# A change to a kernel

A Trainium2 kernel in Tile. Each change is traced through the code before it is run; then its result is given, and at the end why.

## The inputs

From the reference program:

~~~python
D_MODEL = 1024
BATCH = 1
SEQ = 2048
DEPTH = 2
DEC_BATCH = 1
DEC_SEQ = 512
PAST_LEN = 128
GLA_HEADS = 4
GLA_DK = 128
GLA_DV = 128
GLA_KW = GLA_HEADS * GLA_DK
GLA_WIDTH = GLA_HEADS * GLA_DV
GLA_RANK = 16
GLA_TAU = 16.0
GLA_CHUNK = 64
SWA_HEADS = 8
SWA_KV_HEADS = 2
SWA_GROUP = SWA_HEADS // SWA_KV_HEADS
SWA_HD = 64
SWA_WIDTH = SWA_HEADS * SWA_HD
SWA_KVW = SWA_KV_HEADS * SWA_HD
WINDOW = 128
BLOCK = 128
REL_BUCKETS = 32
REL_MAX_DIST = 128
CONV_WIDTH = D_MODEL
CONV_K = 3
DN_ALPHA = (2 * DEPTH) ** 0.25
DN_BETA = (8 * DEPTH) ** -0.25
LN_EPS = 1e-5
NORM_EPS = 1e-6
N_EVEN = (DEPTH + 1) // 2
N_ODD = DEPTH // 2
EVEN_SPLITS = (GLA_KW, GLA_KW, GLA_WIDTH, GLA_WIDTH, 2 * GLA_RANK, SWA_WIDTH, SWA_KVW, SWA_KVW, SWA_WIDTH)
EVEN_IN = sum(EVEN_SPLITS)
EVEN_MIX = GLA_WIDTH + SWA_WIDTH
ODD_IN = 4 * CONV_WIDTH
kernel_name = "hybrid_gla_swa_shortconv_encoder"
_drawn_inputs = setup_inputs
def setup_inputs(seed: int = 0) -> dict:
    key = jax.random.key(seed)
    ks = jax.random.split(key, 20)
    nrm = lambda k, shape, s: jax.random.normal(k, shape, jnp.float32) * s
    return {
        "x_prompt": nrm(ks[0], (BATCH, SEQ, D_MODEL), 1.0),
        "x_sample": nrm(ks[1], (DEC_BATCH, DEC_SEQ, D_MODEL), 1.0),
        "w_in_even": nrm(ks[2], (N_EVEN, D_MODEL, EVEN_IN), D_MODEL ** -0.5),
        "gla_w_up_fwd": nrm(ks[3], (N_EVEN, GLA_RANK, GLA_KW), GLA_RANK ** -0.5),
        "gla_b_fwd": nrm(ks[4], (N_EVEN, GLA_KW), 0.01),
        "gla_w_up_bwd": nrm(ks[5], (N_EVEN, GLA_RANK, GLA_KW), GLA_RANK ** -0.5),
        "gla_b_bwd": nrm(ks[6], (N_EVEN, GLA_KW), 0.01),
        "gla_norm_g": 1.0 + nrm(ks[7], (N_EVEN, GLA_DV), 0.01),
        "swa_sink": nrm(ks[8], (N_EVEN, SWA_HEADS), 0.5),
        "rel_bias": nrm(ks[9], (REL_BUCKETS, SWA_HEADS), 0.5),
        "w_out_even": nrm(ks[10], (N_EVEN, EVEN_MIX, D_MODEL), EVEN_MIX ** -0.5 * DN_BETA),
        "w_in_odd": nrm(ks[11], (N_ODD, D_MODEL, ODD_IN), D_MODEL ** -0.5),
        "conv_w": nrm(ks[12], (N_ODD, CONV_K, CONV_WIDTH), CONV_K ** -0.5),
        "w_out_odd": nrm(ks[13], (N_ODD, CONV_WIDTH, D_MODEL), CONV_WIDTH ** -0.5 * DN_BETA),
        "ln_g": 1.0 + nrm(ks[14], (DEPTH, D_MODEL), 0.01),
        "ln_b": nrm(ks[15], (DEPTH, D_MODEL), 0.01),
    }
def setup_inputs(seed=0):
    import zlib
    import numpy as np
    out = dict(_drawn_inputs(seed))
    spreads = {}
    factors = {'gla_w_up_fwd': 4.976,
     'gla_b_fwd': 26.457,
     'gla_w_up_bwd': 4.897,
     'gla_b_bwd': 24.829,
     'gla_norm_g': 27.114,
     'swa_sink': 64.0,
     'rel_bias': 7.166,
     'ln_g': 3.842,
     'ln_b': 3.696}
    for name, (base, spread) in spreads.items():
        noise = np.random.default_rng([zlib.crc32(name.encode()), seed]).standard_normal(out[name].shape)
        drawn = base * np.exp(spread * noise) if base else spread * noise
        out[name] = jnp.asarray(drawn.astype(out[name].dtype))
    for name, factor in factors.items():
        out[name] = (out[name] * factor).astype(out[name].dtype)
    return out
~~~

## The kernel

This version passes the check below.

~~~python
import math
import numpy as np
import concourse.bass as bass
import concourse.bacc as bacc
import concourse.tile as tile
from concourse import mybir
from concourse.bass_utils import run_bass_kernel_spmd
F32 = mybir.dt.float32
F32R = mybir.dt.float32r
I32 = mybir.dt.int32
AF = mybir.ActivationFunctionType
ALU = mybir.AluOpType
PSUM = bass.MemoryType.PSUM
D = 1024
SEQ = 2048
DSEQ = 512
T = SEQ + DSEQ
NG = T // 512
NC = T // 128
ALPHA = 4.0 ** 0.25
LN_EPS = 1e-5
NORM_EPS = 1e-6
NEG = -1e30
LEVELS = (1, 2, 4, 8)
def make_layout(i):
    f = np.float32
    a = {}
    x = np.concatenate([np.asarray(i["x_prompt"])[0], np.asarray(i["x_sample"])[0]], 0)
    a["x"] = x
    a["xT"] = np.ascontiguousarray(x.reshape(NG, 512, 2, 4, 128).transpose(0, 2, 4, 3, 1))
    w = np.asarray(i["w_in_even"])[0]
    qa, ka, va, za, gd, qb, kb, vb, zb = np.split(w, np.cumsum([512, 512, 512, 512, 32, 512, 128, 128]), axis=1)
    zbp = zb.reshape(D, 2, 4, 64).transpose(0, 2, 1, 3).reshape(D, 512)
    ch = np.concatenate([ka, qa, kb, qb, za, zbp], 1)
    a["w_ch"] = np.ascontiguousarray(ch.reshape(8, 128, 21, 128).transpose(2, 1, 0, 3))
    tk = np.concatenate([va, vb, gd], 1)
    a["w_tok"] = np.ascontiguousarray(tk.reshape(4, 2, 128, 2, 336).transpose(3, 0, 2, 1, 4))
    for nm, wu, b, o in (("up_b", "gla_w_up_bwd", "gla_b_bwd", 16), ("up_f", "gla_w_up_fwd", "gla_b_fwd", 0)):
        s = np.zeros((128, 512), f)
        for r in range(3):
            s[32 * r + o:32 * r + o + 16] = np.asarray(i[wu])[0]
        s[96] = np.asarray(i[b])[0]
        s[97] = np.asarray(i[b])[0]
        a[nm] = s
    wo = np.asarray(i["w_out_even"])[0]
    wob = wo[512:].reshape(2, 4, 64, D).transpose(1, 0, 2, 3).reshape(512, D)
    wo = np.concatenate([wo[:512], wob], 0)
    lay_out = lambda m: np.ascontiguousarray(m.reshape(4, 2, 128, 2, 512).transpose(3, 0, 2, 1, 4))
    a["w_oe"] = lay_out(wo)
    bg, cg, h, z = np.split(np.asarray(i["w_in_odd"])[0], 4, axis=1)
    od = np.stack([m.reshape(8, 128, 8, 128).transpose(2, 1, 0, 3) for m in (z, cg, h, bg)], 1)
    a["w_od"] = np.ascontiguousarray(od)
    a["w_oo"] = lay_out(np.asarray(i["w_out_odd"])[0])
    a["conv"] = np.ascontiguousarray(np.asarray(i["conv_w"])[0].reshape(3, 8, 128).transpose(2, 1, 0))
    a["norm_g"] = np.asarray(i["gla_norm_g"])[0].reshape(128, 1)
    a["sink"] = np.ascontiguousarray(np.broadcast_to(np.asarray(i["swa_sink"])[0], (128, 8)))
    a["relb"] = np.asarray(i["rel_bias"])
    a["ln_g"] = np.asarray(i["ln_g"])
    a["ln_b"] = np.asarray(i["ln_b"])
    a["ident"] = np.eye(128, dtype=f)
    m = np.zeros((128, 4, 32), np.int32)
    j = np.arange(128)[:, None] % 32
    ii = np.arange(32)[None, :]
    for n, s in enumerate(LEVELS):
        m[:, n] = (j // (2 * s) == ii // (2 * s)) & (j // s != ii // s)
    a["lmask"] = m
    r = np.arange(512) - 255
    n = np.abs(r)
    large = 8 + (np.log(np.maximum(n, 1) / 8) / np.log(128 / 8) * 8).astype(np.int32)
    bucket = (r > 0) * 16 + np.where(n < 8, n, np.minimum(large, 15))
    oh = np.zeros((32, 512), f)
    ok = n <= 128
    oh[bucket[ok], np.arange(512)[ok]] = 1.0
    a["onehot"] = oh
    a["mline"] = np.ascontiguousarray(np.broadcast_to(np.where(ok, 0.0, NEG).astype(f), (8, 512)))
    hl = np.zeros((128, 2), f)
    hl[:64, 0] = 1.0
    hl[96, 0] = 1.0
    hl[64:96, 1] = 1.0
    hl[97, 1] = 1.0
    a["hl"] = hl
    return a
def mk(t, off, dims):
    b = t[:]
    return bass.AP(b.tensor, b.offset + off, [list(b.ap[0])] + [list(d) for d in dims])
class Urgent:
    def __init__(self, tc, engine):
        self.tc, self.engine = tc, engine
    def __getattr__(self, name):
        f = getattr(self.engine, name)
        def call(*a, **k):
            with self.tc.high_priority(1000000):
                return f(*a, **k)
        return call
class Engines:
    def __init__(self, tc, nc, tensor):
        self.tensor = Urgent(tc, nc.tensor) if tensor else nc.tensor
        self.vector, self.scalar, self.gpsimd, self.sync = (
            Urgent(tc, e) for e in (nc.vector, nc.scalar, nc.gpsimd, nc.sync))
class Trunk:
    def __init__(self, tc, nc, I, y_out, ctx):
        self.tc, self.nc, self.I, self.y_out = tc, nc, I, y_out
        self.dense = Engines(tc, nc, False)
        self.first = Engines(tc, nc, True)
        P = lambda name, bufs, **k: ctx.enter_context(tc.tile_pool(name=name, bufs=bufs, **k))
        self.const = P("const", 1)
        self.stp = P("stp", 8)
        self.wp = P("wp", 2)
        self.yp = P("yp", 4)
        self.e2 = P("e2p", 1)
        self.md = P("mdp", 5)
        self.mg = P("mgp", 5)
        self.ms = P("msp", 3)
        self.small = P("small", 3)
        self.acc = P("acc", 4, space=PSUM)
        self.psg = P("psg", 2, space=PSUM)
        self.pss = P("pss", 2, space=PSUM)
        dr = lambda n, s: nc.dram_tensor(n, s, F32, kind="Internal").ap()
        self.q_s = dr("q_s", (NC, 128, 512))
        self.k_s = dr("k_s", (NC, 128, 512))
        self.d_s = dr("d_s", (NC, 128, 2, 512))
        self.v_s = dr("v_s", (NC, 128, 512))
        self.ga_s = dr("ga_s", (NC, 128, 512))
        self.gb_s = dr("gb_s", (NC, 128, 512))
        self.qb_s = dr("qb_s", (NC, 64, 8, 128))
        self.kb_s = dr("kb_s", (64, 2, T))
        self.vb_s = dr("vb_s", (NC, 128, 128))
        self.sb_s = dr("sb_s", (NC, 128, 512))
        self.line_s = dr("line_s", (8, 512))
        self.bias_s = dr("bias_s", (8, 128, 512))
        self.up = None
        self.mix_s = dr("mix_s", (NG, 2, 128, 4, 512))
        self.x1_s = dr("x1_s", (T, D))
        self.sf = {}
    def pd(self, shape=(128, 512), dt=F32):
        return self.acc.tile(list(shape), dt, tag="acc", name="acc")
    def pg(self, shape=(128, 512), dt=F32):
        return self.psg.tile(list(shape), dt, tag="psg", name="psg")
    def pw(self, shape=(128, 512), dt=F32):
        return self.pss.tile(list(shape), dt, tag="pss", name="pss")
    def m2(self, shape=(128, 512), dt=F32):
        return self.md.tile(list(shape), dt, tag="md", name="md")
    def mG(self, shape=(128, 512), dt=F32):
        return self.mg.tile(list(shape), dt, tag="mg", name="mg")
    def mS(self, shape=(128, 512), dt=F32):
        return self.ms.tile(list(shape), dt, tag="ms", name="ms")
    def sm(self, shape, tag, dt=F32):
        return self.small.tile(list(shape), dt, tag=tag, name=tag)
    def weight(self, src, n=1024):
        nc = self.dense
        raw = self.wp.tile([128, 1024], F32, tag="ws", name="ws", bufs=3)[:, :n]
        nc.sync.dma_start(raw, src)
        hi = self.wp.tile([128, 1024], F32R, tag="wh", name="wh")[:, :n]
        lo = self.wp.tile([128, 1024], F32R, tag="wl", name="wl")[:, :n]
        nc.scalar.copy(hi, raw)
        nc.gpsimd.tensor_tensor(lo, raw, hi.bitcast(F32), op=ALU.subtract)
        return hi, lo
    def split(self, src, hi, lo):
        nc = self.dense
        r = self.m2()
        nc.sync.dma_start(r[:], src)
        nc.scalar.copy(hi, r[:])
        nc.vector.tensor_tensor(lo, r[:], hi.bitcast(F32), op=ALU.subtract)
    def dense_ch(self, src, xh, xl):
        nc = self.dense
        wh, wl = self.weight(src.rearrange("p k c -> p (k c)"))
        p = self.acc.tile([128, 512], F32, tag="acc", name="acc")
        for k in range(8):
            c = slice(k * 128, k * 128 + 128)
            nc.tensor.matmul(p[:], wh[:, c], xh(k), start=(k == 0), stop=False)
            nc.tensor.matmul(p[:], wh[:, c], xl(k), start=False, stop=False)
        for k in range(8):
            c = slice(k * 128, k * 128 + 128)
            nc.tensor.matmul(p[:], wl[:, c], xh(k), start=False, stop=(k == 7))
        return p
    def dense_tok(self, src, n, tiles):
        nc = self.dense
        out = []
        for i, t in enumerate(tiles):
            out.append(self.acc.tile([128, 512], F32, tag="acc", name="acc")[:, :n] if i < 4 else self.pw()[:, :n])
        for kc in range(4):
            wh, wl = self.weight(src[kc].rearrange("p k c -> p (k c)"), 2 * n)
            ks = [(2 * kc + kk, slice(kk * n, kk * n + n)) for kk in range(2)]
            def high(xh, xl, p):
                for k, c in ks:
                    nc.tensor.matmul(p, xh(k), wh[:, c], start=(k == 0), stop=False)
                    nc.tensor.matmul(p, xl(k), wh[:, c], start=False, stop=False)
            def low(xh, p):
                for k, c in ks:
                    nc.tensor.matmul(p, xh(k), wl[:, c], start=False, stop=(k == 7))
            for (xh, xl), p in zip(tiles, out):
                high(xh, xl, p)
                if kc == 3:
                    low(xh, p)
            if kc < 3:
                for (xh, xl), p in zip(tiles, out):
                    low(xh, p)
        return out
    def log_sig(self, z, out):
        nc = self.dense
        nc.scalar.activation(out, z, AF.Abs)
        nc.scalar.activation(out, out, AF.Exp, scale=-1.0)
        nc.scalar.activation(out, out, AF.Ln, bias=1.0)
        nc.vector.scalar_tensor_tensor(out, z, 0.0, out, op0=ALU.min, op1=ALU.subtract)
    def silu(self, z, out, g=None):
        nc = self.dense
        self.log_sig(z, out)
        nc.scalar.activation(out, out, AF.Exp)
        if g is None:
            nc.vector.tensor_tensor(out, z, out, op=ALU.mult)
        else:
            nc.vector.scalar_tensor_tensor(out, z, g, out, op0=ALU.mult, op1=ALU.mult)
    def rstd(self, nc, out, var, scale, eps):
        nc.scalar.activation(out, var, AF.Ln, scale=scale, bias=eps)
        nc.scalar.activation(out, out, AF.Exp, scale=-0.5)
    def load(self, n, shape, dt=F32):
        t = self.const.tile(list(shape), dt, name=n)
        self.nc.sync.dma_start(t[:], self.I[n])
        return t
    def setup(self):
        nc, I, c = self.nc, self.I, self.const
        nc.scalar.preload_act_table_set("natural_log_exp_and_others")
        load = self.load
        self.ident = load("ident", (128, 128))
        self.hl = load("hl", (128, 2))
        self.norm_g = load("norm_g", (128, 1))
        self.eps = c.tile([128, 2], F32, name="eps")
        nc.vector.memset(self.eps[:, 0:1], LN_EPS)
        nc.vector.memset(self.eps[:, 1:2], NORM_EPS)
        self.one = c.tile([128, 1], F32, name="one")
        nc.vector.memset(self.one[:], 1.0)
    def setup_up(self):
        nc, I = self.dense, self.I
        self.up = []
        for n in ("up_b", "up_f"):
            raw = self.mG()
            nc.sync.dma_start(raw[:], I[n])
            hi = self.mG(dt=F32R)
            nc.scalar.copy(hi[:], raw[:])
            lo = self.mG()
            nc.vector.tensor_tensor(lo[:], raw[:], hi[:].bitcast(F32), op=ALU.subtract)
            nc.vector.tensor_scalar(lo[:], lo[:], self.hl[:, 1:2], None, op0=ALU.mult)
            st = self.e2.tile([128, 512], F32R, tag="ln" + n[-1], name="ln" + n[-1])
            nc.vector.scalar_tensor_tensor(st[:], hi[:].bitcast(F32), self.hl[:, 0:1], lo[:], op0=ALU.mult, op1=ALU.add)
            self.up.append(st)
    def setup_late(self):
        nc, I, c = self.nc, self.I, self.const
        load = self.load
        self.lmask = load("lmask", (128, 4, 32), I32)
        self.conv = load("conv", (128, 8, 3))
        self.sink = load("sink", (128, 8))
        self.nsink = c.tile([128, 8], F32, name="nsink")
        nc.vector.tensor_scalar(self.nsink[:], self.sink[:], -1.0, None, op0=ALU.mult)
        self.lmask16 = load("m16", (128, 32), I32)
    def setup_bias(self):
        nc, I, c = self.nc, self.I, self.const
        oh = self.mS((32, 512))
        nc.sync.dma_start(oh[:], I["onehot"])
        ml = self.mS((8, 512))
        nc.sync.dma_start(ml[:], I["mline"])
        rb = c.tile([32, 8], F32, name="relb")
        nc.sync.dma_start(rb[:], I["relb"])
        p = self.pw()
        nc.tensor.matmul(p[:8], rb[:], oh[:], start=True, stop=True)
        line = self.mS((8, 512))
        nc.vector.tensor_tensor(line[:], p[:8], ml[:], op=ALU.add)
        nc.sync.dma_start(self.line_s, line[:])
        for h in range(8):
            rows = self.mS()
            nc.sync.dma_start(rows[:], self.line_s[h:h + 1].broadcast_to([128, 512]))
            nc.sync.dma_start(self.bias_s[h], rows[:])
        self.bias = c.tile([128, 8, 384], F32, name="bias")
        b = self.bias_s
        nc.sync.dma_start(self.bias[:], bass.AP(b.tensor, b.offset + 127, [[511, 128], [65536, 8], [1, 384]]))
    def e1(self, g):
        nc, I = self.dense, self.I
        xh, xl = [], []
        for hf in range(2):
            lo = self.stp.tile([128, 4, 512], F32R, tag="st", name="st")
            hi = self.stp.tile([128, 4, 512], F32R, tag="st", name="st")
            for k in range(4):
                self.split(I["xT"][g, hf, :, k], hi[:, k], lo[:, k])
            xh.append(hi)
            xl.append(lo)
        fh = lambda k: xh[k // 4][:, k % 4]
        fl = lambda k: xl[k // 4][:, k % 4]
        cs = slice(4 * g, 4 * g + 4)
        tiles = [((lambda k, t=t: fh(k)[:, t * 128:t * 128 + 128]), (lambda k, t=t: fl(k)[:, t * 128:t * 128 + 128]))
                 for t in range(4)]
        p0 = self.dense_tok(I["w_tok"][0], 336, tiles)
        for t in range(4):
            v = self.m2()
            nc.scalar.copy(v[:, :336], p0[t])
            nc.sync.dma_start(self.v_s[4 * g + t, :, :336], v[:, :336])
        p1 = self.dense_tok(I["w_tok"][1], 336, tiles)
        rs = []
        for t in range(4):
            r = self.m2()
            nc.vector.tensor_copy(r[:, :336], p1[t])
            nc.sync.dma_start(self.v_s[4 * g + t, :, 336:], r[:, :176])
            nc.sync.dma_start(self.vb_s[4 * g + t], r[:, 176:304])
            rs.append(r)
        pg = self.pd()
        for t in range(4):
            nc.tensor.transpose(pg[:32, t * 128:t * 128 + 128], rs[t][:, 304:336], self.ident[:])
        if self.up is None:
            self.setup_up()
        G = self.m2(dt=F32R)
        nc.scalar.copy(G[0:32], pg[:32])
        nc.vector.tensor_tensor(G[32:64], pg[:32], G[0:32].bitcast(F32), op=ALU.subtract)
        nc.scalar.copy(G[64:96], pg[:32])
        nc.scalar.copy(G[96:128], self.one[96:128].broadcast_to([32, 512]))
        def decay(d, h):
            p = self.pd()
            nc.tensor.matmul(p[:], self.up[d][:, h * 128:h * 128 + 128], G[:], start=True, stop=True)
            o = self.m2()
            self.log_sig(p[:], o[:])
            nc.scalar.activation(o[:], o[:], AF.Exp, scale=1.0 / 16.0)
            nc.sync.dma_start(self.d_s[cs, :, d, h * 128:h * 128 + 128].rearrange("c p t -> p c t"),
                              o[:].rearrange("p (c t) -> p c t", c=4))
        def put(dst, h, o):
            nc.sync.dma_start(dst[cs, :, h * 128:h * 128 + 128].rearrange("c p t -> p c t"),
                              o[:].rearrange("p (c t) -> p c t", c=4))
        W = I["w_ch"]
        for u in range(21):
            p = self.dense_ch(W[u], fh, fl)
            if u < 4:
                o = self.m2()
                nc.scalar.copy(o[:], p[:])
                put(self.k_s, u, o)
                decay(0, u)
            elif u < 8:
                o = self.m2()
                nc.scalar.activation(o[:], p[:], AF.Copy, scale=128.0 ** -0.5)
                put(self.q_s, u - 4, o)
                decay(1, u - 4)
            elif u == 8:
                o = self.m2()
                nc.scalar.copy(o[:], p[:])
                for kv in range(2):
                    nc.sync.dma_start(self.kb_s[:, kv, g * 512:g * 512 + 512], o[64 * kv:64 * kv + 64])
            elif u < 13:
                o = self.m2()
                nc.scalar.activation(o[:], p[:], AF.Copy, scale=0.125)
                for hh in range(2):
                    nc.sync.dma_start(self.qb_s[cs, :, 2 * (u - 9) + hh].rearrange("c p t -> p c t"),
                                      o[64 * hh:64 * hh + 64].rearrange("p (c t) -> p c t", c=4))
            else:
                o = self.m2()
                self.silu(p[:], o[:], self.norm_g[:, 0:1] if u < 17 else None)
                put(self.ga_s if u < 17 else self.gb_s, (u - 13) % 4, o)
    def bwd(self, c, first, S):
        nc = self.first
        a = self.mG((128, 4, 128))
        nc.vector.memset(a[:, :, 0:1], 1.0)
        nc.sync.dma_start(a[:, :, 1:128], self.d_s[c, :, 0].rearrange("p (h t) -> p h t", h=4)[:, :, 0:127])
        last = self.sm((128, 4, 1), "alast")
        nc.sync.dma_start(last[:], self.d_s[c, :, 0].rearrange("p (h t) -> p h t", h=4)[:, :, 127:128])
        kt = self.mG((128, 4, 128))
        nc.sync.dma_start(kt[:].rearrange("p h t -> p (h t)"), self.k_s[c])
        v = self.mG()
        nc.sync.dma_start(v[:], self.v_s[c])
        for h in range(4):
            nc.vector.tensor_tensor_scan(a[:, h], a[:, h], self.one[:].broadcast_to([128, 128]), 1.0,
                                         op0=ALU.mult, op1=ALU.min)
        nc.vector.tensor_tensor(kt[:], kt[:], a[:], op=ALU.mult)
        nc.vector.tensor_tensor(last[:], last[:], a[:, :, 127:128], op=ALU.mult)
        pt = self.pg((128, 4, 128))
        for h in range(4):
            nc.tensor.transpose(pt[:, h], kt[:, h], self.ident[:])
        kk = self.mG((128, 4, 128))
        nc.scalar.copy(kk[:], pt[:])
        pv = self.pg((128, 4, 128))
        for h in range(4):
            nc.tensor.matmul(pv[:, h], kk[:, h], v[:, h * 128:h * 128 + 128], start=True, stop=True)
        Sn = self.e2.tile([128, 4, 128], F32, tag="S", name="S", bufs=2)
        if S is None:
            nc.scalar.copy(Sn[:], pv[:])
        else:
            for h in range(4):
                nc.vector.scalar_tensor_tensor(Sn[:, h], S[:, h], last[:, h], pv[:, h], op0=ALU.mult, op1=ALU.add)
        nc.sync.dma_start(self.sb_s[c - 1], Sn[:].rearrange("p h t -> p (h t)"))
        return Sn
    def gla(self, c, first, last):
        nc, e2 = self.nc, self.e2
        QK = e2.tile([128, 4, 512], F32, tag="QK", name="QK")
        T1 = e2.tile([128, 2, 512], F32, tag="tA", name="tA")
        T2 = e2.tile([128, 2, 256], F32, tag="tB", name="tB")
        q = self.mG()
        nc.sync.dma_start(q[:], self.q_s[c])
        nc.sync.dma_start(T1[:], self.d_s[c])
        nc.sync.dma_start(QK[:, 3], self.k_s[c])
        nc.sync.dma_start(QK[:, 2], self.k_s[c])
        v = self.mG()
        nc.sync.dma_start(v[:], self.v_s[c])
        nc.vector.tensor_tensor(QK[:, 0:2], q[:].unsqueeze(1).broadcast_to([128, 2, 512]), T1[:], op=ALU.mult)
        def blocks(out, lhs, rhs):
            for h in range(4):
                for p in range(4):
                    o = h * 128 + 32 * p
                    nc.tensor.matmul(out[32 * p:32 * p + 32, h], lhs(o), rhs(o), start=True, stop=True,
                                     tile_position=(0, 32 * p))
        acmp = self.sm((128, 4, 32), "acmp")
        pd = self.pg((128, 4, 32))
        blocks(pd, lambda o: mk(QK, 1536 + o, [[1, 32]]), lambda o: mk(q, o, [[1, 32]]))
        nc.vector.tensor_copy(acmp[:], pd[:])
        cur, nxt = T1, T2
        base = None
        for li, s in enumerate((1, 2, 4, 8, 16, 32, 64)):
            n = 512 // s
            nb = 256 // s
            if s <= 16:
                if s == 1:
                    km, ko = QK, 1536
                else:
                    km, ko = self.mG(), 0
                    kd = km[:].rearrange("p (b two s) -> p b two s", two=2, s=s)
                    nc.scalar.copy(kd[:, :, 0], mk(QK, 1536, [[2 * s, nb], [1, s]]))
                    nc.scalar.copy(kd[:, :, 1], mk(QK, 1024 + s, [[2 * s, nb], [1, s]]))
                lhs = lambda o: mk(km, ko + o, [[1, 32]])
                rhs = lambda o: mk(QK, o, [[2 * s, 16 // s], [512 + s, 2], [1, s]])
                if s < 16:
                    pl = self.pg((128, 4, 32))
                    blocks(pl, lhs, rhs)
                    nc.vector.copy_predicated(acmp[:], self.lmask[:, li].unsqueeze(1).broadcast_to([128, 4, 32]), pl[:])
                else:
                    base = self.pg((128, 4, 128))
                    for h in range(4):
                        for p in range(4):
                            o = h * 128 + 32 * p
                            nc.tensor.matmul(base[32 * p:32 * p + 32, h, 32 * p:32 * p + 32], lhs(o), rhs(o),
                                             start=True, stop=True, tile_position=(0, 32 * p))
            else:
                for h in range(4):
                    for b in range(64 // s):
                        lo, hi = 2 * s * b, 2 * s * b + s
                        nc.tensor.matmul(base[lo:lo + s, h, hi:hi + s], mk(QK, 1536 + h * 128 + lo, [[1, s]]),
                                         mk(QK, 512 + h * 128 + hi, [[1, s]]), start=True, stop=True,
                                         tile_position=(0, lo))
                        nc.tensor.matmul(base[hi:hi + s, h, lo:lo + s], mk(QK, 1024 + h * 128 + hi, [[1, s]]),
                                         mk(QK, h * 128 + lo, [[1, s]]), start=True, stop=True,
                                         tile_position=(0, hi))
            tot = lambda off, step: mk(cur, off, [[2, nb], [step, 2], [0, s]])
            if s < 64:
                kk = mk(QK, 1024 + s, [[2 * s, nb], [512 - s, 2], [1, s]])
                nc.vector.tensor_tensor(kk, kk, tot(0, n + 1), op=ALU.mult)
            elif not last:
                kk = mk(QK, 1536, [[128, 4], [1, 64]])
                nc.vector.tensor_tensor(kk, kk, mk(cur, n + 1, [[2, 4], [0, 64]]), op=ALU.mult)
            qq = mk(QK, 0, [[2 * s, nb], [512 + s, 2], [1, s]])
            nc.vector.tensor_tensor(qq, qq, tot(1, n - 1), op=ALU.mult)
            if s < 64 or not last:
                nc.vector.tensor_tensor(mk(nxt, 0, [[1, n]]), mk(cur, 0, [[2, n]]), mk(cur, 1, [[2, n]]), op=ALU.mult)
            cur, nxt = nxt, cur
        A = self.mG((128, 4, 128))
        nc.scalar.copy(A[:], base[:])
        for p in range(4):
            r = slice(32 * p, 32 * p + 32)
            m = self.lmask16[r].unsqueeze(1).broadcast_to([32, 4, 32])
            nc.vector.copy_predicated(A[r, :, r], m, acmp[r])
        Sb = None
        if not last:
            Sb = self.mG((128, 4, 128))
            nc.sync.dma_start(Sb[:].rearrange("p h t -> p (h t)"), self.sb_s[c])
        Sf = self.sf.get("s") if not first else None
        po = self.pg((128, 4, 128))
        for h in range(4):
            hs = slice(h * 128, h * 128 + 128)
            mm = [(A[:, h], v[:, hs])]
            if Sf is not None:
                mm.append((QK[:, 1, hs], Sf[:, h]))
            if Sb is not None:
                mm.append((QK[:, 0, hs], Sb[:, h]))
            for i, (l, r) in enumerate(mm):
                nc.tensor.matmul(po[:, h], l, r, start=(i == 0), stop=(i == len(mm) - 1))
        if not last:
            pt = self.pg((128, 4, 128))
            for h in range(4):
                nc.tensor.transpose(pt[:, h], QK[:, 3, h * 128:h * 128 + 128], self.ident[:])
            kt = self.mG((128, 4, 128))
            nc.scalar.copy(kt[:], pt[:])
            pv = self.pg((128, 4, 128))
            for h in range(4):
                nc.tensor.matmul(pv[:, h], kt[:, h], v[:, h * 128:h * 128 + 128], start=True, stop=True)
            Sn = e2.tile([128, 4, 128], F32, tag="S", name="S", bufs=2)
            if Sf is None:
                nc.scalar.copy(Sn[:], pv[:])
            else:
                for h in range(4):
                    nc.vector.scalar_tensor_tensor(Sn[:, h], Sf[:, h], mk(cur, 4 + h, [[1, 1]]), pv[:, h],
                                                   op0=ALU.mult, op1=ALU.add)
            self.sf["s"] = Sn
        ss = self.sm((128, 4), "ss")
        on = self.mG((128, 4, 128))
        for h in range(4):
            nc.scalar.activation(on[:, h], po[:, h], AF.Square, accum_out=ss[:, h:h + 1])
        self.rstd(nc, ss[:], ss[:], 1.0 / 128.0, self.eps[:, 1:2])
        for h in range(4):
            nc.scalar.activation(on[:, h], po[:, h], AF.Copy, scale=ss[:, h:h + 1])
        pt = self.pg((128, 4, 128))
        for h in range(4):
            nc.tensor.transpose(pt[:, h], on[:, h], self.ident[:])
        ga = self.mG((128, 4, 128))
        nc.sync.dma_start(ga[:].rearrange("p h t -> p (h t)"), self.ga_s[c])
        nc.vector.tensor_tensor(ga[:], pt[:], ga[:], op=ALU.mult)
        t = (c % 4) * 128
        nc.sync.dma_start(self.mix_s[c // 4, 0, :, :, t:t + 128], ga[:])
    def swa(self, c, first, last):
        nc, e2 = self.nc, self.e2
        k0, k1 = (1 if first else 0), (2 if last else 3)
        nk = k1 - k0
        a, b = k0 * 128, k1 * 128
        t0 = (c - 1 + k0) * 128
        w = nk * 128
        Pt = e2.tile([128, 8, 384], F32, tag="P", name="P")
        raw = mk(Pt, 0, [[128, 8], [1, 128]])
        for x in range(2):
            nc.sync.dma_start(raw[64 * x:64 * x + 64], self.qb_s[c])
        kr = mk(Pt, 1024, [[w, 2], [1, w]])
        for x in range(2):
            nc.sync.dma_start(kr[64 * x:64 * x + 64], self.kb_s[:, :, t0:t0 + w])
        Q = e2.tile([128, 8, 128], F32R, tag="Q", name="Q")
        nc.scalar.copy(Q[:], raw)
        nc.vector.tensor_tensor(Q[64:128], raw[64:128], Q[64:128].bitcast(F32), op=ALU.subtract)
        K = [e2.tile([128, 2, 384], F32R, tag="K%d" % x, name="K%d" % x) for x in range(2)]
        nc.scalar.copy(K[0][:, :, :w], kr)
        nc.vector.tensor_tensor(K[1][:, :, :w], kr, K[0][:, :, :w].bitcast(F32), op=ALU.subtract)
        V = e2.tile([128, 3, 128], F32, tag="V", name="V")
        nc.sync.dma_start(V[:, :nk], self.vb_s[c - 1 + k0:c - 1 + k1].rearrange("b p d -> p b d"))
        mx = self.sm((128, 8), "mx")
        for h in range(8):
            p = self.pw()
            nc.tensor.matmul(p[:, :w], Q[:, h], K[0][:, h // 4, :w], start=True, stop=False)
            nc.tensor.matmul(p[:, :w], Q[:, h], K[1][:, h // 4, :w], start=False, stop=True)
            nc.vector.tensor_tensor_reduce(out=Pt[:, h, :w], in0=p[:, :w], in1=self.bias[:, h, a:b], scale=1.0,
                                           scalar=NEG, op0=ALU.add, op1=ALU.max, accum_out=mx[:, h:h + 1])
        nm = self.sm((128, 8), "nm")
        nc.vector.scalar_tensor_tensor(nm[:], mx[:], -1.0, self.nsink[:], op0=ALU.mult, op1=ALU.min)
        es = self.sm((128, 8), "es")
        nc.vector.tensor_tensor(es[:], self.sink[:], nm[:], op=ALU.add)
        nc.scalar.activation(es[:], es[:], AF.Exp)
        den = self.sm((128, 8), "den")
        for h in range(8):
            nc.scalar.activation(Pt[:, h, :w], Pt[:, h, :w], AF.Exp, bias=nm[:, h:h + 1], accum_out=den[:, h:h + 1])
        nc.vector.tensor_tensor(den[:], den[:], es[:], op=ALU.add)
        nc.vector.reciprocal(den[:], den[:])
        for h in range(8):
            nc.vector.tensor_scalar(Pt[:, h, :w], Pt[:, h, :w], den[:, h:h + 1], None, op0=ALU.mult)
        po = self.pw((128, 4, 128))
        for kb in range(nk):
            PT = []
            for kv in range(2):
                pt = self.pw((128, 4, 128))
                for gq in range(4):
                    nc.tensor.transpose(pt[:, gq], Pt[:, 4 * kv + gq, kb * 128:kb * 128 + 128], self.ident[:])
                ptb = self.mS((128, 4, 128))
                if kv == 0:
                    nc.scalar.copy(ptb[:], pt[:])
                else:
                    nc.vector.tensor_copy(ptb[:], pt[:])
                PT.append(ptb)
            for kv in range(2):
                nc.tensor.matmul(po[64 * kv:64 * kv + 64], V[:, kb, 64 * kv:64 * kv + 64], PT[kv][:],
                                 start=(kb == 0), stop=(kb == nk - 1), tile_position=(0, 64 * kv))
        gb = self.mS((128, 4, 128))
        nc.sync.dma_start(gb[:].rearrange("p h t -> p (h t)"), self.gb_s[c])
        nc.vector.tensor_tensor(gb[:], po[:], gb[:], op=ALU.mult)
        t = (c % 4) * 128
        nc.sync.dma_start(self.mix_s[c // 4, 1, :, :, t:t + 128], gb[:])
    def seq(self, g):
        return (0, 16) if g < 4 else (16, 20)
    def e2_group(self, g):
        c0, c1 = self.seq(g)
        for c in range(4 * g, 4 * g + 4):
            self.gla(c, c == c0, c == c1 - 1)
            self.swa(c, c == c0, c == c1 - 1)
    def out_ln(self, W, tiles, rows, res, layer, dst, end=False):
        nc = self.dense
        g = self.e2.tile([128, D], F32, tag="lnf", name="lnf")
        b = self.e2.tile([128, D], F32, tag="lnb", name="lnb")
        nc.sync.dma_start(g[:], self.I["ln_g"][layer:layer + 1].broadcast_to([128, D]))
        nc.sync.dma_start(b[:], self.I["ln_b"][layer:layer + 1].broadcast_to([128, D]))
        ys = []
        for r in rows:
            y = self.yp.tile([128, D], F32, tag="y", name="y")
            nc.sync.dma_start(y[:], res[r * 128:r * 128 + 128])
            ys.append(y)
        def half(hf, y, p):
            c = slice(hf * 512, hf * 512 + 512)
            nc.vector.scalar_tensor_tensor(y[:, c], y[:, c], ALPHA, p, op0=ALU.mult, op1=ALU.add)
        def norm(y, r):
            st = self.sm((128, 2, 6), "bst")
            for hf in range(2):
                nc.vector.bn_stats(st[:, hf], y[:, hf * 512:hf * 512 + 512])
            mv = self.sm((128, 2), "mv")
            nc.vector.bn_aggr(mv[:], st[:].rearrange("p a b -> p (a b)"))
            self.rstd(nc, mv[:, 1:2], mv[:, 1:2], 1.0, self.eps[:, 0:1])
            nc.vector.scalar_tensor_tensor(y[:], y[:], mv[:, 0:1], g[:], op0=ALU.subtract, op1=ALU.mult)
            nc.vector.scalar_tensor_tensor(y[:], y[:], mv[:, 1:2], b[:], op0=ALU.mult, op1=ALU.add)
            nc.sync.dma_start(dst[r * 128:r * 128 + 128], y[:])
        for y, p in zip(ys, self.dense_tok(W[0], 512, tiles)):
            half(0, y, p)
        if not end:
            for y, p in zip(ys, self.dense_tok(W[1], 512, tiles)):
                half(1, y, p)
            for y, r in zip(ys, rows):
                norm(y, r)
            return
        wh = [self.stp.tile([128, 4, 512], F32R, tag="st", name="st") for _ in range(2)]
        wl = [self.stp.tile([128, 4, 512], F32R, tag="st", name="st") for _ in range(2)]
        for kc in range(4):
            raw = self.wp.tile([128, 2, 512], F32, tag="ws", name="ws", bufs=3)
            nc.sync.dma_start(raw[:], W[1, kc])
            hi, lo = (t[kc // 2][:, 2 * (kc % 2):2 * (kc % 2) + 2] for t in (wh, wl))
            nc.scalar.copy(hi, raw[:])
            nc.gpsimd.tensor_tensor(lo, raw[:], hi.bitcast(F32), op=ALU.subtract)
        for (xh, xl), y, r in zip(tiles, ys, rows):
            p = self.pd()
            for k in range(8):
                h, l = wh[k // 4][:, k % 4], wl[k // 4][:, k % 4]
                nc.tensor.matmul(p[:], xh(k), h, start=(k == 0), stop=False)
                nc.tensor.matmul(p[:], xh(k), l, start=False, stop=False)
                nc.tensor.matmul(p[:], xl(k), h, start=False, stop=(k == 7))
            half(1, y, p[:])
            norm(y, r)
    def out_even(self, g):
        nc = self.dense
        mh, ml = [], []
        for hf in range(2):
            hi = self.stp.tile([128, 4, 512], F32R, tag="st", name="st")
            lo = self.stp.tile([128, 4, 512], F32R, tag="st", name="st")
            for k in range(4):
                self.split(self.mix_s[g, hf, :, k], hi[:, k], lo[:, k])
            mh.append(hi)
            ml.append(lo)
        tiles = [((lambda k, t=t: mh[k // 4][:, k % 4, t * 128:t * 128 + 128]),
                  (lambda k, t=t: ml[k // 4][:, k % 4, t * 128:t * 128 + 128])) for t in range(4)]
        self.out_ln(self.I["w_oe"], tiles, range(4 * g, 4 * g + 4), self.I["x"], 0, self.x1_s)
    def odd(self, g):
        nc, I = self.dense, self.I
        c0, c1 = self.seq(g)
        first, last = 4 * g == c0, 4 * g + 4 == c1
        xh = [self.stp.tile([128, 4, 512], F32R, tag="st", name="st") for _ in range(2)]
        xl = [self.stp.tile([128, 4, 512], F32R, tag="st", name="st") for _ in range(2)]
        for hf in range(2):
            for t in range(4):
                r = (4 * g + t) * 128
                y = self.m2()
                nc.sync.dma_start(y[:], self.x1_s[r:r + 128, hf * 512:hf * 512 + 512])
                pt = (self.pg if 1 <= g <= 3 else self.pd)((128, 4, 128))
                for k in range(4):
                    self.first.tensor.transpose(pt[:, k], y[:, k * 128:k * 128 + 128], self.ident[:])
                o = xh[hf][:, :, t * 128:t * 128 + 128]
                nc.scalar.copy(o, pt[:])
                nc.vector.tensor_tensor(xl[hf][:, :, t * 128:t * 128 + 128], pt[:], o.bitcast(F32), op=ALU.subtract)
        fh = lambda k: xh[k // 4][:, k % 4]
        fl = lambda k: xl[k // 4][:, k % 4]
        mh = [self.stp.tile([128, 4, 512], F32R, tag="st", name="st") for _ in range(2)]
        ml = [self.stp.tile([128, 4, 512], F32R, tag="st", name="st") for _ in range(2)]
        if first:
            self.halo = None
        if not last:
            tl = self.sm((128, 8), "tlast")
            sl = self.sm((128, 8), "slast")
            cl = self.sm((128, 8), "clast")
        if not first:
            t0 = self.sm((128, 8), "tfirst")
        for ct in range(8):
            pz = self.dense_ch(I["w_od"][ct, 0], fh, fl)
            sz = self.m2()
            self.silu(pz[:], sz[:])
            pc = self.dense_ch(I["w_od"][ct, 1], fh, fl)
            ph = self.dense_ch(I["w_od"][ct, 2], fh, fl)
            tt = self.m2()
            nc.scalar.copy(tt[:], pc[:])
            nc.vector.tensor_tensor(tt[:], tt[:], ph[:], op=ALU.mult)
            cw = lambda i: self.conv[:, ct, i:i + 1]
            cv = self.m2()
            nc.scalar.activation(cv[:], tt[:], AF.Copy, scale=cw(1))
            nc.vector.scalar_tensor_tensor(cv[:, 1:], tt[:, :511], cw(0), cv[:, 1:], op0=ALU.mult, op1=ALU.add)
            nc.vector.scalar_tensor_tensor(cv[:, :511], tt[:, 1:], cw(2), cv[:, :511], op0=ALU.mult, op1=ALU.add)
            if not first:
                nc.vector.scalar_tensor_tensor(cv[:, 0:1], self.halo[0][:, ct:ct + 1], cw(0), cv[:, 0:1],
                                               op0=ALU.mult, op1=ALU.add)
                nc.vector.tensor_copy(t0[:, ct:ct + 1], tt[:, 0:1])
            pb = self.dense_ch(I["w_od"][ct, 3], fh, fl)
            nc.vector.tensor_tensor(sz[:], pb[:], sz[:], op=ALU.mult)
            if not last:
                nc.vector.tensor_copy(tl[:, ct:ct + 1], tt[:, 511:512])
                nc.vector.tensor_copy(sl[:, ct:ct + 1], sz[:, 511:512])
                nc.vector.tensor_copy(cl[:, ct:ct + 1], cv[:, 511:512])
            nc.vector.tensor_tensor(sz[:], sz[:], cv[:], op=ALU.mult)
            o = mh[ct // 4][:, ct % 4]
            nc.scalar.copy(o, sz[:])
            nc.vector.tensor_tensor(ml[ct // 4][:, ct % 4], sz[:], o.bitcast(F32), op=ALU.subtract)
        tiles = [((lambda k, t=t: mh[k // 4][:, k % 4, t * 128:t * 128 + 128]),
                  (lambda k, t=t: ml[k // 4][:, k % 4, t * 128:t * 128 + 128])) for t in range(4 if last else 3)]
        rows = list(range(4 * g, 4 * g + len(tiles)))
        if not first:
            ch, cl_ = self.carry
            _, hs, hc = self.halo
            nc.vector.tensor_tensor(t0[:], t0[:], self.conv[:, :, 2], op=ALU.mult)
            nc.vector.tensor_tensor(hc[:], hc[:], t0[:], op=ALU.add)
            nc.vector.tensor_tensor(hc[:], hc[:], hs[:], op=ALU.mult)
            nc.vector.tensor_copy(ch[:, :, 127], hc[:])
            nc.vector.tensor_tensor(cl_[:, :, 127], hc[:], ch[:, :, 127].bitcast(F32), op=ALU.subtract)
            tiles.insert(0, ((lambda k: ch[:, k]), (lambda k: cl_[:, k])))
            rows.insert(0, 4 * g - 1)
        self.out_ln(I["w_oo"], tiles, rows, self.x1_s, 1, self.y_out, g == 3)
        if not last:
            self.halo = (tl, sl, cl)
            self.carry = [self.e2.tile([128, 8, 128], F32R, tag="carry%d" % i, name="carry%d" % i) for i in range(2)]
            for dst, m in zip(self.carry, (mh, ml)):
                for hf in range(2):
                    nc.vector.tensor_copy(dst[:, 4 * hf:4 * hf + 4], m[hf][:, :, 384:512].bitcast(F32))
    def bwd_seq(self, g):
        c0, c1 = self.seq(g)
        for c in range(4 * g + 3, 4 * g - 1, -1):
            if c == c1 - 1:
                self.bst = None
            if c > c0:
                self.bst = self.bwd(c, c == c0, self.bst)
    def run(self):
        nc = self.nc
        self.setup()
        self.e1(4)
        self.setup_late()
        self.setup_bias()
        self.e1(3)
        self.bwd_seq(4)
        self.e2_group(4)
        self.e1(2)
        self.bwd_seq(3)
        self.e1(1)
        self.bwd_seq(2)
        self.out_even(4)
        self.e1(0)
        self.bwd_seq(1)
        self.bwd_seq(0)
        for g in range(4):
            self.e2_group(g)
        self.odd(4)
        self.out_even(0)
        for g in range(4):
            if g < 3:
                self.out_even(g + 1)
            self.odd(g)
def build(nc, arrays):
    from contextlib import ExitStack
    I = {n: nc.dram_tensor("in_" + n, a.shape, mybir.dt.from_np(a.dtype), kind="ExternalInput").ap()
         for n, a in arrays.items()}
    y = nc.dram_tensor("out_y", (T, D), F32, kind="ExternalOutput").ap()
    with tile.TileContext(nc) as tc:
        with ExitStack() as ctx:
            Trunk(tc, nc, I, y, ctx).run()
def kernel(**inputs):
    arrays = make_layout(inputs)
    j = np.arange(128)[:, None] % 32
    arrays["m16"] = (j // 16 == np.arange(32)[None, :] // 16).astype(np.int32)
    nc = bacc.Bacc("TRN2", target_bir_lowering=False, num_devices=1)
    build(nc, arrays)
    r = run_bass_kernel_spmd(nc, [{"in_" + n: a for n, a in arrays.items()}], core_ids=[0])
    y = r.results[0]["out_y"]
    return y[None, :SEQ], y[None, SEQ:]
~~~

## The check

Each version is built for the chip and then run in the instruction-level simulator with its race detector on. The run must end, and the outputs must be finite and agree with the reference within bounds. A version can fail by a data race, a semaphore race, a deadlock, NaN or inf, wrong values, a read of memory that it has not written, or a refusal by the build. The simulator fills memory that was never written with NaN and refuses most reads of bytes that still belong to an earlier tile. Tile gives a tile its slot at its first write; tiles of one tag take their slots in the order in which the code first writes them, while other ready work may be reordered; a deadlock over slots is found when the kernel is built.

## Change 1, to the kernel above

~~~diff
--- before.py
+++ after.py
@@ -109,7 +109,7 @@
         self.yp = P("yp", 4)
         self.e2 = P("e2p", 1)
         self.md = P("mdp", 5)
-        self.mg = P("mgp", 5)
+        self.mg = P("mgp", 4)
         self.ms = P("msp", 3)
         self.small = P("small", 3)
         self.acc = P("acc", 4, space=PSUM)
@@ -155,12 +155,15 @@
         nc.scalar.copy(hi, raw)
         nc.gpsimd.tensor_tensor(lo, raw, hi.bitcast(F32), op=ALU.subtract)
         return hi, lo
-    def split(self, src, hi, lo):
+    def split(self, src, hi, lo, pieces=1):
         nc = self.dense
-        r = self.m2()
-        nc.sync.dma_start(r[:], src)
-        nc.scalar.copy(hi, r[:])
-        nc.vector.tensor_tensor(lo, r[:], hi.bitcast(F32), op=ALU.subtract)
+        for k in range(0, 4, 2):
+            r = self.yp.tile([128, 2, 512], F32, tag="y", name="y")
+            for i in range(0, 2, 2 // pieces):
+                nc.sync.dma_start(r[:, i:i + 2 // pieces], src[:, k + i:k + i + 2 // pieces])
+            for i in range(2):
+                nc.scalar.copy(hi[:, k + i], r[:, i])
+                nc.vector.tensor_tensor(lo[:, k + i], r[:, i], hi[:, k + i].bitcast(F32), op=ALU.subtract)
     def dense_ch(self, src, xh, xl):
         nc = self.dense
         wh, wl = self.weight(src.rearrange("p k c -> p (k c)"))
@@ -278,8 +281,7 @@
         for hf in range(2):
             lo = self.stp.tile([128, 4, 512], F32R, tag="st", name="st")
             hi = self.stp.tile([128, 4, 512], F32R, tag="st", name="st")
-            for k in range(4):
-                self.split(I["xT"][g, hf, :, k], hi[:, k], lo[:, k])
+            self.split(I["xT"][g, hf], hi, lo, 2 if g == 4 else 1)
             xh.append(hi)
             xl.append(lo)
         fh = lambda k: xh[k // 4][:, k % 4]
@@ -368,7 +370,7 @@
         pt = self.pg((128, 4, 128))
         for h in range(4):
             nc.tensor.transpose(pt[:, h], kt[:, h], self.ident[:])
-        kk = self.mG((128, 4, 128))
+        kk = self.e2.tile([128, 4, 128], F32, tag="tB", name="tB")
         nc.scalar.copy(kk[:], pt[:])
         pv = self.pg((128, 4, 128))
         for h in range(4):
@@ -393,6 +395,10 @@
         nc.sync.dma_start(QK[:, 2], self.k_s[c])
         v = self.mG()
         nc.sync.dma_start(v[:], self.v_s[c])
+        Sb = None
+        if not last:
+            Sb = e2.tile([128, 4, 128], F32, tag="Sb", name="Sb")
+            nc.sync.dma_start(Sb[:].rearrange("p h t -> p (h t)"), self.sb_s[c])
         nc.vector.tensor_tensor(QK[:, 0:2], q[:].unsqueeze(1).broadcast_to([128, 2, 512]), T1[:], op=ALU.mult)
         def blocks(out, lhs, rhs):
             for h in range(4):
@@ -458,10 +464,6 @@
             r = slice(32 * p, 32 * p + 32)
             m = self.lmask16[r].unsqueeze(1).broadcast_to([32, 4, 32])
             nc.vector.copy_predicated(A[r, :, r], m, acmp[r])
-        Sb = None
-        if not last:
-            Sb = self.mG((128, 4, 128))
-            nc.sync.dma_start(Sb[:].rearrange("p h t -> p (h t)"), self.sb_s[c])
         Sf = self.sf.get("s") if not first else None
         po = self.pg((128, 4, 128))
         for h in range(4):
@@ -629,8 +631,7 @@
         for hf in range(2):
             hi = self.stp.tile([128, 4, 512], F32R, tag="st", name="st")
             lo = self.stp.tile([128, 4, 512], F32R, tag="st", name="st")
-            for k in range(4):
-                self.split(self.mix_s[g, hf, :, k], hi[:, k], lo[:, k])
+            self.split(self.mix_s[g, hf], hi, lo)
             mh.append(hi)
             ml.append(lo)
         tiles = [((lambda k, t=t: mh[k // 4][:, k % 4, t * 128:t * 128 + 128]),
~~~

### Trace

1. Hunks in order.
- `self.mg = P("mgp", 4)`: tag `mg` goes from 5 to 4 slots of 2048 B per partition.
- `split(...)`: now fills a whole `[128, 4, 512]` half through two `yp` tiles of tag `y`, 4096 B each, instead of four `md` tiles. `pieces` sets the number of DMAs per tile.
- `e1`: one `split` call per half, with `pieces` 2 for g=4 and 1 otherwise.
- `bwd`: `kk` moves from tag `mg` to tag `tB` in `e2p` (1 slot).
- `gla`: `Sb` moves from `mg` to a new one-slot tag `Sb` and its load moves to the top; the old block is removed.
- `out_even`: one `split` call per half on `mix_s`.

2. Space. `mg` loses 2048 B. `Sb` is 4·128·4 = 2048 B in a pool with one buffer. `kk` is 4·128·4 = 2048 B, and `T2` in `tB` is 2·256·4 = 2048 B, so `tB` does not grow. The `y` tile was 1024·4 = 4096 B and the new shape 2·512·4 is the same. The net change is 0 B.

3. Indices in `split`. `xT` is (5, 2, 128, 4, 512) after the transpose, so `I["xT"][g, hf]` is (128, 4, 512).
- pieces=1: `range(0, 2, 2)` gives i=0 and n=2, so `r[:, 0:2]` receives `src[:, k:k+2]` for k=0 and then k=2.
- pieces=2: `range(0, 2, 1)` gives i=0, 1 and n=1: `r[:, 0:1]` from `src[:, k:k+1]`, and `r[:, 1:2]` from `src[:, k+1:k+2]`.

Both halves of `r` are written before `r[:, i]` is read. The destinations are `hi[:, 0..3]` and `lo[:, 0..3]`, each once. `mix_s[g, hf]` is also (128, 4, 512). Argument order: `e1` passes `hi, lo` and appends `hi` to `xh`; `out_even` passes the same order and `hi` goes to `mh`. The mapping matches the former one.

4. Operand legality. `hi` is now a tile, and it is indexed before `.bitcast(F32)`, giving the same `[128, 512]` view as before. The copy runs on ScalarE and the subtract on VectorE, SBUF to SBUF, both starting at partition 0. The DMAs copy F32 to F32 from the sync queue, so no cast is asked of it.

5. Could tag `y` run out or form a cycle? In `split` each `r` dies after its two copies and two subtracts, none of which needs another `y` tile. `out_even(g)` first writes four `r` tiles and then four `y` tiles. The `r` tiles need only `st` slots for `hi` and `lo`, of which there are 8; `out_even` takes 4, and the earlier holders are released by earlier code. Then the four `y` of `out_ln` take the slots. `odd(0)` has 3 rows, `odd(1)` and `odd(2)` have 4, `odd(4)` has 4.

6. `odd(3)` has 5 rows against 4 slots, so it needs its own look. The fifth `y` waits for the first. The first needs `half(0)`, `half(1)` and `norm`, which need accumulators p and the weights in `wh`, `wl`. The fifth accumulator sits in `pss` (`i < 4 else self.pw()`), so it holds none of the four `acc` slots. Once the first `half(0)` frees an `acc` bank, `p = self.pd()` can proceed, then `norm(y, r)` and the store release the slot. The fifth row's load depends on nothing in reverse. The new users of `y` all come earlier in code order: the last is `out_even(3)`, whose `r` tiles end before `odd(3)`. No cycle is added.

7. `mg` with four slots. `bwd` now holds `a`, `kt` and `v`, three at once. `gla` trips: `q`, `v` (2 live); at s=2 `km` makes 3, with `q` free after `pd` and the `QK` product. At s=4, 8 and 16 a further `km` needs the previous one only until its matmuls are done. After the levels: `v`, `A` (2), then `kt` (3), `on`, `ga`. At every allocation in code order at most 3 others are live.

8. Does a rotating slot choice break this? With strict rotation over 4, `km` at s=16 would land on `v`'s slot, which stays live until `po`. Over 5, the passing code's order q, v, four `km`, A would put `A` on that same slot, also while `v` is live, since `A` must precede the matmul that reads `v`. That would already hang, so slots come from a free pool, and four suffice. `setup_up` holds `raw`, `hi`, `lo`, three at once, and the second pass waits only for finished tiles.

9. `kk` in `tB`. The writer is `nc.scalar.copy(kk[:], pt[:])`, all 512 columns, before the `pv` matmuls read it. Suspicion: can an urgent `bwd` occupy `tB` or `psg` while a `gla` still needs it? In `run`, `bwd_seq(3)` follows `e2_group(4)`. Tag order makes chunk 19's `T2` come before chunk 15's `kk`; the `pt` of `bwd` takes a `psg` slot only after every `psg` tile of chunk 19 has been written. `T2` is released by work that takes no later `psg` slot. Conversely `gla(0)` follows `bwd_seq(0)`, and its `T2` waits for the last `kk`, which dies at its four matmuls.

10. `Sb` moved up. Its bytes are `sb_s[c]`, written by `bwd(c+1)` through `self.sb_s[c - 1]`. For c=0..14, `bwd_seq(3)` down to `bwd_seq(0)` cover bwd 15..1, all before `e2_group(0)`. For c=16..18, `bwd_seq(4)` ran bwd 19..17 first. c=15 and c=19 have `last` true and skip both load and use. The DRAM write/read pair is tracked as before. The guard `if Sb is not None` still sees the name, set on both paths. With one slot, the load of chunk c+1 waits for chunk c's `po` matmuls, which never need the next `Sb`.

11. Removed waits: only the late load of `Sb` left its place; its data edge follows the tile. In `e1`, `md` loses users, which only relaxes it. The matmul operands `QK[:, 0, hs]` and `Sb[:, h]` are unchanged in shape and F32 dtype.

12. Weighing: no arithmetic changes, space is level, and indices cover all blocks. The riskiest new access is the shared use of tag `y` near the five-row group, closed by the short life of `r` in `split` and by `self.pw()` for the fifth accumulator. The next is `kk` in the one-slot `tB`, closed by `bwd` and `gla` never overlapping in code order. The forecast is a pass.

Verdict before the run: it passes the check (chance of passing: 90 in 100).

### Result

The version deadlocked.

~~~text
DeadlockException: Deadlock detected!
Tile lnb_6510 (needed by I-6512, InstDMACopy from kernel.py::93) is waiting for a slot of tag 'lnb' (without tag= or offset=, a tile's tag is its name) of pool 'e2p' (bufs=1); all of that tag's slots are held by lnb_423.
Tile lnf_6509 (needed by I-6511, InstDMACopy from kernel.py::93) is waiting for a slot of tag 'lnf' (without tag= or offset=, a tile's tag is its name) of pool 'e2p' (bufs=1); all of that tag's slots are held by lnf_432.
Tile y_6819 (needed by I-6820, InstDMACopy from kernel.py::93) is waiting for a slot of tag 'y' (without tag= or offset=, a tile's tag is its name) of pool 'yp' (bufs=4); all of that tag's slots are held by y_6513, y_6515, y_6517, y_6519.
Tile wh_6911 (needed by I-6913, InstTensorCopy from kernel.py::93) is waiting for a slot of tag 'wh' (without tag= or offset=, a tile's tag is its name) of pool 'wp' (bufs=2); all of that tag's slots are held by wh_6851, wh_6881.
Tile mv_6810 (needed by I-6811, InstBNStatsAggregate from kernel.py::93) is waiting for a slot of tag 'mv' (without tag= or offset=, a tile's tag is its name) of pool 'small' (bufs=3); all of that tag's slots are held by mv_6780, mv_6790, mv_6800.
Tile ws_7015 (needed by I-7016, InstDMACopy from kernel.py::93) is waiting for a slot of tag 'ws' (without tag= or offset=, a tile's tag is its name) of pool 'wp' (bufs=3); all of that tag's slots are held by ws_6909, ws_6939, ws_6985.
If the tiles on a line above must be live at the same time, raise bufs= for their tag or give some of them another tag.
  line 762, in kernel: build(nc, arrays)
  line 754, in build: with tile.TileContext(nc) as tc:
~~~

## Trying a fix

`lnb_423` and `lnf_432` are the `st` tiles of `setup_up`, kept in `self.up` and read by every `decay` through `e1(0)`. In `run`, `out_even(4)` stands before `e1(0)`, so its `lnb_6510` and `lnf_6509` wait for those decays. Until they load, `norm` cannot finish, and the rows `y_6513` to `y_6519` fill tag `y`. Formerly `e1(0)` split through `md` and ran ahead. The changed line `r = self.yp.tile([128, 2, 512], F32, tag="y", name="y")` makes `y_6819`, the first split tile of `e1(0)`, wait for those rows: a cycle. The waits on `wh`, `ws` and `mv` follow from it. A repair must complete `self.up`'s uses without later `y` tiles. Calling `e1(0)` first does so, without another buffer and with the new split intact.

~~~diff
--- before.py
+++ after.py
@@ -735,6 +735,6 @@
         self.e1(1)
         self.bwd_seq(2)
+        self.e1(0)
         self.out_even(4)
-        self.e1(0)
         self.bwd_seq(1)
         self.bwd_seq(0)
~~~

After the swap the last decays precede `out_even(4)`, so `lnb` and `lnf` wait only on earlier code, and the split tiles of `e1(0)` precede the four `y` rows. Space is unchanged, and `mix_s[4]` does not depend on `e1(0)`. Each call takes four of eight `st` slots. The remaining risk is a hidden wait in four-slot `mg` or the five-row `odd(3)`; code order leaves at most three other `mg` tiles live, and no split follows `odd(3)`. Chance of passing: 90 in 100.

The patched version passed the check.

The run confirms that the swap removes the deadlock and that nothing else fails the check; the patched version was not run on a chip. The patch cures the fault and keeps the whole change. It gives up the earlier place of `out_even(4)`, whose work may now yield to `e1(0)`. The first try's "must complete `self.up`'s uses without later `y` tiles" is too strong: separate tags for those weights would also break this cycle, given space.

## Why change 1 failed

The rule is the slot order stated with the check: tiles of one tag are first written in code order, and a slot held by a tile whose last reader is still blocked is not given on. A tile may therefore wait for later code only while that code needs no slot or data that itself waits, directly or through other tags, for the waiting tile. Before the change `split` used `self.m2()`, so `e1(0)` could run past the waiting `norm` and free the weights.

On a chip. The build stops while the instructions are being ordered, so no program exists and nothing reaches a chip.

The trace in hindsight. Step 5 failed. It asked whether `y` could cycle, but followed the `r` tiles that precede the `y` tiles inside `out_even`. It never took the reverse order, `self.out_even(4)` then `self.e1(0)`, where new `r` tiles queue behind four long-lived `y` tiles. Its clause "none of which needs another `y` tile" is true, but says nothing about who holds the slots.

Step 6 holds for `odd(3)`, but it took "`norm(y, r)` and the store release the slot" without asking what `norm` reads, and nobody asked it for `out_even(4)`. No step visited `lnf` and `lnb`. `tag="ln" + n[-1]` in `setup_up`, `tag="lnf"` in `out_ln`, the one-buffer pool and the call order in `run` showed the dependence before the run.

Step 11 said that the loss of `md` users "only relaxes it", which is true of `md` but leaves out the tag that gains them. Those users were what kept the input of `e1(0)` independent of `out_even(4)`. Step 12 therefore named the right tag but closed it at the five-row group, the wrong place; the patched version passes with that group as it was.

To carry over. When a short-lived tile moves into another tag, list that tag's holders just before each new use and follow what their last readers wait for, one-slot tiles kept across phases included. A short life of the new tile does not close the question.
